# A change to a kernel

A Trainium2 kernel in raw Bass. Each change is traced through the code before it is run; then its result is given, and at the end why.

## The inputs

From the reference program:

~~~python
D_MODEL = 1024
BATCH = 1
SEQ = 256
DEPTH = 1
CHUNK = 64
GLA_HEADS = 4
GLA_DK = 64
GLA_DV = 128
GLA_GATE_RANK = 16
GLA_TAU = 16.0
ATT_HEADS = 8
ATT_DH = 64
IDX_HEADS = 8
IDX_DH = 32
TOPK_MAX = 256
Q_BLOCK = CHUNK
REL_BUCKETS = 32
REL_MAX_DIST = 128
N_GROUPS = 4
EXPERTS_PER_GROUP = 8
N_EXPERTS = N_GROUPS * EXPERTS_PER_GROUP
EXPERT_TOPK = 2
D_EXPERT = 128
EPS = 1e-6
GLA_QK_W = GLA_HEADS * GLA_DK
GLA_V_W = GLA_HEADS * GLA_DV
ATT_W = ATT_HEADS * ATT_DH
IDX_Q_W = IDX_HEADS * IDX_DH
SPLITS = (GLA_QK_W, GLA_QK_W, GLA_V_W, GLA_V_W, GLA_GATE_RANK, ATT_W, ATT_W, ATT_W, IDX_Q_W, IDX_DH, IDX_HEADS, D_MODEL, D_MODEL)
D_IN = 2 * GLA_QK_W + 2 * GLA_V_W + GLA_GATE_RANK + 3 * ATT_W + IDX_Q_W + IDX_DH + IDX_HEADS + 2 * D_MODEL
DEPTH_2 = 2
N_A_LAYERS = DEPTH_2 // 2
N_B_LAYERS = DEPTH_2 - N_A_LAYERS
D_FF = 2816
D_RNN = 1344
N_LRU_BLOCKS = 16
LRU_BLOCK = D_RNN // N_LRU_BLOCKS
CONV_WIDTH = 4
LRU_C = 8.0
N_HEADS = 16
HEAD_DIM = 64
Q_BLOCK_2 = 128
def setup_inputs(seed=0):
    out = dict(first_inputs(seed))
    for name, value in second_inputs(seed + 1).items():
        if name != "x":
            out[name + "_2"] = value
    return out
def setup_inputs(seed=0):
    import zlib
    import numpy as np
    out = dict(_drawn_inputs(seed))
    spreads = {}
    factors = {'g_gla': 4.161,
     'g_q': 8.0,
     'g_k': 8.0,
     'b_re': 8.0,
     'rg_b_a_2': 21.656,
     'rg_b_x_2': 8.0,
     'rel_bias': 3.267,
     'b_rg': 6.391,
     'ffn1_post_g_2': 2.727,
     'ffn2_post_g_2': 3.395,
     'kv_norm_g_2': 2.914}
    for name, (base, spread) in spreads.items():
        noise = np.random.default_rng([zlib.crc32(name.encode()), seed]).standard_normal(out[name].shape)
        drawn = base * np.exp(spread * noise) if base else spread * noise
        out[name] = jnp.asarray(drawn.astype(out[name].dtype))
    for name, factor in factors.items():
        out[name] = (out[name] * factor).astype(out[name].dtype)
    return out
~~~

## The kernel

This version passes the check below. Parts that the changes do not touch are left out, as marked.

~~~python
from contextlib import ExitStack
import numpy as np
import concourse.bass as bass
from concourse import mybir
F32 = mybir.dt.float32
F32R = mybir.dt.float32r
I32 = mybir.dt.int32
ALU = mybir.AluOpType
ACT = mybir.ActivationFunctionType
AX_X = mybir.AxisListType.X
P = 128
D = 1024
T = 256
NT = T // P
KT = D // P
CH = 64
EPS = 1e-6
RING = 6
PIECE = 1024
WID = 512
C_QA, C_KA, C_VA, C_RA, C_AL = 0, 256, 512, 1024, 1536
C_QB, C_KB, C_VB, C_QI, C_KI, C_WI, C_GA = 1552, 2064, 2576, 3088, 3344, 3376, 3384
MIXW = C_GA
D_IN = C_GA + 2 * D
E_N = 32
FF = 2816
FT = FF // P
RNN = 1344
NB, BW = 16, 84
RB, RN, RG = 112, 3, 4
BAND = ((0, 168), (0, 336), (112, 336))
BAND_AT = (0, 168, 448)
# ... lines 33 to 47 left out
        lo, hi = CONST[name]
# ... lines 49 to 61 left out
    for at in (0, 32, 64, 96):
# ... lines 63 to 84 left out
class Plan:
# ... lines 86 to 94 left out
    def step(self, i):
        return 2 if i + 1 < len(self.real) and not self.real[i + 1] else 1
def ffn_flags(n):
    return [True, True, False] + [True] * (3 * n - 2)
PLAN = Plan()
# ... lines 100 to 116 left out
RG_CHUNKS = [(RNN * z + c * WID, min(WID, RNN - c * WID)) for z in (1, 0) for c in range(3)]
HID0 = {"moe": 0, "ffn0": E_N, "ffn1": E_N + FT, "ffn2": E_N + 2 * FT, "ffn3": E_N + 3 * FT}
# ... lines 119 to 121 left out
def two_blocks(nc, A, consts, out):
    with ExitStack() as ctx:
# ... lines 124 to 127 left out
        def over(name, cols, dt, home, at, parts=P):
# ... lines 129 to 131 left out
        ps = ctx.enter_context(nc.psum_tensor("ps", [P, 8, 512], F32))
        raw = sb("raw", [RING, PIECE])
        w_hi = sb("w_hi", [RING, PIECE], F32R)
        w_lo = sb("w_lo", [RING, PIECE], F32R)
        x_res = sb("x_res", [NT, D])
        diag = sb("diag", [NT, P])
        rb = sb("rb", [T])
        xT_both = sb("xT_both", [2, KT, T], F32R)
        xT_hi, xT_lo = xT_both[:, 0], xT_both[:, 1]
        hid_hi = sb("hid_hi", [2, T], F32R)
        hid_lo = sb("hid_lo", [2, T], F32R)
        hid_sil = sb("hid_sil", [4, T])
        hid, sil = hid_sil[:, 0:2, :], hid_sil[:, 2:4, :]
# ... lines 145 to 156 left out
        lo_done = sem("lo_done")
        used = sem("used")
# ... lines 159 to 166 left out
        norm_rb = sem("norm_rb")
        norm_tr = sem("norm_tr")
        gate_scaled = sem("gate_scaled")
# ... lines 170 to 172 left out
        norm_hi = sem("norm_hi")
        xT_ready = sem("xT_ready")
        silu_done = sem("silu_done")
        hid_mul = sem("hid_mul")
        hid_scl = sem("hid_scl")
        hid_cmb = sem("hid_cmb")
        hid_hi_ok = sem("hid_hi_ok")
        hid_ready = sem("hid_ready")
# ... lines 181 to 189 left out
        def sig(name):
            if name not in names:
                names[name] = sem(name)
            return names[name]
        def C(name, rows=P):
            lo, hi = CONST[name]
            return con[0:rows, lo:hi]
        ident = C("ident")
        def ar(at, n, parts=P):
            return arena[0:parts, at:at + n]
        small_at = [0]
        def sm(n):
            at = small_at[0]
# ... lines 203 to 209 left out
        S_BR = sm(36)
        S_SSQ = sm(2)
        S_RSTD = sm(2)
        S_SQRT = sm(2)
        S_YSQRT = sm(2)
        S_WARM = sm(1)
# ... lines 216 to 229 left out
        def s_(at, n=1, parts=P):
            return small[0:parts, at:at + n]
# ... lines 232 to 260 left out
        wr_hi = sb("wr_hi", [KT, 36], F32R)
        wr_lo = sb("wr_lo", [KT, 36], F32R)
        strip_dram = nc.dram_tensor("strip_dram", (8, 384), F32, kind="Internal")
        comb_dram = nc.dram_tensor("comb_dram", (E_N, T), F32, kind="Internal")
        comb_b = ar(0, E_N * T).rearrange("p (e t) -> p e t", e=E_N)
        R_ = E_N * T
        lg = ar(R_, 72).rearrange("p (t c) -> p t c", t=NT)
        combT = ar(R_ + 96, 256)
        lgT = ar(R_ + 1700, 256, 36)
# ... lines 270 to 317 left out
        RB_AT = {1: 1, 2: 2, 4: 3, 5: 4, 7: 5, 8: 6}
# ... lines 319 to 325 left out
        def slot_view(buf, s, kn, cw, parts=P):
            return buf[0:parts, s, 0:kn * cw].rearrange("p (k c) -> p k c", k=kn)
# ... lines 328 to 336 left out
        def col_piece(ph, w, f):
            if ph == "moe":
                return w.rearrange("e (p k) c -> e p k c", p=P)[bass.ds(f, 1)].rearrange("e p k c -> (e p) k c")
            return w.rearrange("(p k) (f c) -> p k f c", p=P, c=P)[:, :, bass.ds(f, 1), :].rearrange("p k f c -> p k (f c)")
        def row_piece(ph, w, f):
            if ph == "moe":
                return w[bass.ds(f, 1)].rearrange("e p c -> (e p) c")
            return w.rearrange("(f p) c -> f p c", p=P)[bass.ds(f, 1)].rearrange("f p c -> (f p) c")
        @block.sync
        def _(sp):
            def piece(i, dst, src, w=None, slot_i=None):
                if w is not None:
                    sp.wait_ge(lo_done, w)
                elif i >= RING:
                    sp.wait_ge(lo_done, i - RING + 1)
                s = (i if slot_i is None else slot_i) % RING
                sp.dma_start(dst(s), src).then_inc(raw_in[s], 16)
            sp.dma_start(con[:, 0:P + 1], consts[:, 0:P + 1]).then_inc(sig("ident_in"), 16)
            for t in range(NT):
                sp.dma_start(x_res[:, t, :], x2[:, t, :]).then_inc((x_in, sig("x1_in"))[t], 16)
# ... lines 357 to 365 left out
            def feed_forward(ph, n):
                wg, wu, wd = moe_w if ph == "moe" else ffn_w[ph]
                b = PLAN.start[ph]
                def square(s):
                    return slot_view(raw, s, KT, P)
                def flat(s):
                    return raw[:, s, :]
                def step(f, last=False):
                    piece(b + 3 * f, square, col_piece(ph, wg, f))
# ... lines 375 to 383 stand in the diff
                    for j in range(2):
                        srcs += [col_piece(ph, wg, fs[j + 1]), col_piece(ph, wu, fs[j + 1]), row_piece(ph, wd, fs[j])]
                    for j in range(6):
                        piece(None, flat if j % 3 == 2 else square, srcs[j], w=w[j], slot_i=b + 6 + j)
                piece(b + 3 * n, flat, row_piece(ph, wd, n - 1))
            w_in = A["w_in"][0]
            for i, (k0, kn) in enumerate(A_KS):
# ... lines 391 to 393 left out
            for c0 in IN_COLS:
                for k0 in range(0, KT, 2):
                    piece(i, lambda s: slot_view(raw, s, 2, WID), chunk_src(w_in, c0, WID, k0, 2))
                    i += 1
                    if i == 6:
                        sp.dma_start(con[:, P + 1:CN], consts[:, P + 1:CN]).then_inc(const_in, 16)
# ... lines 400 to 425 left out
            for t in range(NT):
                for h in range(2):
                    r = slice(h * WID, (h + 1) * WID)
                    sp.wait_ge(x_ready, X_FINAL + 2 * t + h + 1)
                    sp.dma_start(out2[:, t, r], x_res[:, t, r]).then_inc(sig("out_done"), 16)
            sp.wait_ge(sig("out_done"), 64)
        @block.gpsimd
        def _(pool):
# ... lines 434 to 441 left out
            pool.wait_ge(used, 3)
# ... lines 443 to 461 left out
            pool.wait_ge(sig("strip_out"), 16)
            for h in range(8):
                pool.dma_start(bias_rev[:, h, :], bass.AP(strip_dram, 384 * h, [[1, P], [1, T]]))\
                    .then_inc(sig("bias_in"), 16)
# ... lines 466 to 474 stand in the diff
                    pool.wait_ge(post_used, j)
                pool.dma_start(g_post[:], posts[j % 3][j // 3:j // 3 + 1, :].broadcast_to([P, D])).then_inc(post_in, 16)
                if j == 3:
                    pool.wait_ge(sig("fc_ok"), 1)
                    pool.dma_start(fk[64:65, :, :], fn).then_inc(sig("fk_rows"), 16)
                    pool.dma_start(fk[65:66, :, :], C("rows", 16)).then_inc(sig("fk_rows"), 16)
                if j == 4:
                    pool.wait_ge(used, PLAN.start["q"])
                    pool.dma_start(fq[64:65, :, :], C("rows", 16)).then_inc(sig("fq_rows"), 16)
                    pool.dma_start(fq[65:66, :, :], fc).then_inc(sig("fq_rows"), 16)
                if j == 0:
# ... lines 486 to 488 left out
                    for name, w in (("rg_w_a_2", rg_wa), ("rg_w_x_2", rg_wx)):
                        v = A[name][0].rearrange("(g b) i o -> b i g o", b=4)
                        for blk in range(4):
                            for i in range(RN):
                                lo_, hi_ = max(blk * BW, i * RB), min((blk + 1) * BW, (i + 1) * RB)
                                if lo_ < hi_:
                                    at = BAND_AT[i] + blk * BW - BAND[i][0]
# ... lines 496 to 501 left out
        def _(pe):
            def mm3(o, a_hi, a_lo, b_hi, b_lo, start, stop):
                pe.matmul(o, a_hi, b_hi, start=start, stop=False)
                pe.matmul(o, a_hi, b_lo, start=False, stop=False)
                return pe.matmul(o, a_lo, b_hi, start=False, stop=stop)
            zeros = con[:, CONST["adm"][0] + P:CONST["adm"][0] + 2 * P]
            def keep_warm(n, bank, add_zeros=False, cols=T):
                for _ in range(n):
                    pe.matmul(ps[:, bank, 0:cols], zeros if add_zeros else ident, con[:, 0:cols], start=not add_zeros,
                              stop=not add_zeros)
            WARM = {1: (2, 2, 8), 2: (0, 0, 0), 3: (2, 2, 0), 4: (2, 3, 2), 5: (2, 3, 2), 7: (2, 3, 2), 8: (2, 3, 2)}
            def norm_group(n, t, g):
                if n == 0:
                    pe.wait_ge((x_in, sig("x1_in"))[t], 16)
                elif g == 0 and (n < 3 or t and n != 6):
                    pe.wait_ge(x_part, X_PART[n] + t * (n < 3))
                else:
                    pe.wait_ge(x_ready, X_AT[n] - 1 + t)
                v = x_res[:, t, :].rearrange("p (c k) -> p k c", k=KT)
                for k in range(4):
                    m = pe.transpose(ps[:, 4 + 2 * t + g, k * P:(k + 1) * P], v[:, 4 * g + k, :], ident)
                m.then_inc(norm_tr, 1)
# ... lines 524 to 528 left out
            def norm(n):
                for t in range(NT):
                    norm_tile(n, t)
                if n in WARM:
                    keep_warm(WARM[n][2], 3)
            def spread(n, bank):
                pe.wait_ge(norm_diag, 2 * RB_AT[n])
                for t in range(NT):
                    m = pe.matmul(ps[:, bank, t * P:(t + 1) * P], C("ones"), diag[:, t, :], start=True, stop=True)
                m.then_inc(sig("rb_ps"), 1)
            def token_major(i, bank, k0, kn, cw, first, last, kslot=None, xT=(xT_hi, xT_lo)):
                s = i % RING
                pe.wait_ge(lo_done, i + 1)
# ... lines 542 to 548 left out
                m.then_inc(used, PLAN.step(i))
# ... lines 550 to 554 left out
            def channel_major(s, o, step, xT=(xT_hi, xT_lo)):
                hi, lo = slot_view(w_hi, s, KT, P), slot_view(w_lo, s, KT, P)
                for k in range(KT):
                    m = mm3(o, hi[:, k, :], lo[:, k, :], xT[0][:, k, :], xT[1][:, k, :], k == 0, k == KT - 1)
                m.then_inc(used, step)
            def channel_major_wide(s, bank, step, both):
# ... lines 561 to 568 left out
                m.then_inc(used, step)
            def first_pair(n, i, outs, steps):
                views = [(slot_view(w_hi, (i + z) % RING, KT, P), slot_view(w_lo, (i + z) % RING, KT, P)) for z in range(2)]
                norm_tile(n, 0)
                keep_warm(WARM[n][1], 7)
                for z in range(2):
                    pe.wait_ge(lo_done, i + z + 1)
                for g in range(2):
                    norm_group(n, 1, g)
                keep_warm(WARM[n][2], 3)
                for g in range(2):
                    pe.wait_ge(norm_hi, 4 * n + 3 + g)
                    for z, (hi, lo) in enumerate(views):
                        for k in range(4 * g, 4 * g + 4):
                            pe.matmul(outs[z], hi[:, k, :], xT_hi[:, k, :], start=k == 0, stop=False)
                            pe.matmul(outs[z], lo[:, k, :], xT_hi[:, k, :], start=False, stop=False)
                pe.wait_ge(xT_ready, 4 * (n + 1))
                for z, (hi, lo) in enumerate(views):
# ... lines 587 to 593 stand in the diff
                    s = (b + 3 * par) % RING
                    pe.wait_ge(lo_done, i + 1)
                    channel_major_wide(s, 4 + par, 1, both)
                    if between:
                        between()
                    pe.wait_ge(lo_done, i + 2)
                    channel_major_wide((s + 1) % RING, 6 + par, 1, both)
                def up_narrow(i, par, step):
                    s = (b + 3 * par) % RING
                    xT = (both[:, 0], both[:, 1])
                    pe.wait_ge(lo_done, i + 1)
                    channel_major(s, ps[:, 4 + par, 0:T], 1, xT)
                    pe.wait_ge(lo_done, i + 2)
                    channel_major((s + 1) % RING, ps[:, 6 + par, 0:T], step, xT)
                def down(hc, i, par, first, last, s=None, tiles=range(NT)):
                    if s is None:
                        s = (b + 3 * (1 - par) + 2) % RING
                    pe.wait_ge(hid_ready, hc)
                    pe.wait_ge(lo_done, i + 1)
                    for t in tiles:
                        c = slice(t * P, (t + 1) * P)
                        for h in range(2):
                            r = slice(h * WID, (h + 1) * WID)
# ... lines 617 to 633 stand in the diff
                f = n - 2
                up(None, f * 3 + b, 0)
                down(f + c0, f * 3 + b + 2, 1, False, False)
                up_narrow(f * 3 + b + 3, 1, 1)
                s = (b + 3 * n) % RING
                down(c0 + n - 1, b + 3 * n - 1, 0, False, False, tiles=(0,))
# ... lines 640 to 657 left out
            def qk_transposes(z, bank):
                for a4 in range(4):
                    for t in range(NT):
                        c0 = (C_QB, C_KB)[z] + a4 * P
# ... lines 662 to 667 left out
            for t in range(NT):
                pe.wait_ge(xT_ready, 2 * t + 2)
                for i, (k0, kn) in enumerate(A_KS):
                    pe.wait_ge(lo_done, i + 1)
# ... lines 672 to 675 left out
                    if t:
                        m.then_inc(used, 1)
# ... lines 678 to 717 left out
            for a2 in range(2):
                for t in range(NT):
                    at = 4 * a2 + 2 * t
# ... lines 721 to 798 left out
            def branch(j):
# ... lines 800 to 802 left out
                bank = ((2, 0), (6, 4))[z][h]
# ... lines 804 to 836 left out
            def out_half(k, t):
                i = PLAN.start["out"] + k
                s = i % RING
                c = slice(t * P, (t + 1) * P)
                pe.wait_ge(lo_done, i + 1)
                for h in range(2):
                    r = slice(h * WID, (h + 1) * WID)
                    m = mm3(ps[:, 2 * t + h, :], xT_hi[:, k, c], xT_lo[:, k, c], w_hi[:, s, r], w_lo[:, s, r],
                            k == 0, k == KT - 1)
                if t:
                    m.then_inc(used, 1)
                elif k == KT - 1:
                    m.then_inc(sig("out0_done"), 1)
# ... lines 850 to 852 left out
            for t in range(NT):
                out_half(0, t)
            mix_transposes(1)
            for k in (1, 2, 3):
                for t in range(NT):
                    out_half(k, t)
# ... lines 859 to 894 stand in the diff
                if g:
                    pe.wait_ge(sig("r_done"), RN * g)
                for j in range(RN):
                    at = RNN + (RN * g + j) * RB
                    for t in range(NT):
# ... lines 900 to 902 left out
            def gate_transposes(g):
# ... lines 904 to 908 left out
                for j in range(RN):
                    at = (RN * g + j) * RB
# ... lines 911 to 914 left out
            def rg_gates(g):
# ... lines 916 to 918 left out
                for z, w, ready in ((0, rg_wa, "r_ps"), (1, rg_wx, "i_ps")):
# ... lines 920 to 923 left out
                    for j in range(RN):
                        terms = ((0, 1), (1, 0, 2), (2, 1))[j]
                        for i in terms:
                            c1 = min(BAND[i][1], (j + 1) * RB)
                            at = BAND_AT[i] + j * RB - BAND[i][0]
# ... lines 929 to 931 left out
            def rg_out(g, tiles=range(RN), tokens=range(NT)):
                pe.wait_ge(sig("rgm_ok"), g + 1)
                for j in tiles:
# ... lines 935 to 937 left out
                    pe.wait_ge(lo_done, i + 1)
# ... lines 939 to 944 left out
                    if 1 in tokens:
                        m.then_inc(used, 1)
# ... lines 947 to 956 left out
            views = [(slot_view(w_hi, (PLAN.start["rgin"] + q) % RING, 2, WID),
                      slot_view(w_lo, (PLAN.start["rgin"] + q) % RING, 2, WID)) for q in range(4)]
            def rounded(t, g):
                pe.wait_ge(norm_hi, 4 * 3 + 2 * t + g + 1)
                for q in (2 * g, 2 * g + 1):
                    pe.wait_ge(lo_done, PLAN.start["rgin"] + q + 1)
                    for k in range(2):
                        for w in views[q]:
                            pe.matmul(ps[:, t, :], xT_hi[:, 2 * q + k, t * P:(t + 1) * P], w[:, k, :],
                                      start=q == 0 and k == 0 and w is views[q][0], stop=False)
# ... lines 967 to 1133 left out
        def _(act):
# ... lines 1135 to 1139 left out
            def hi(i, cols=PIECE, parts=P):
                if i >= len(PLAN.real) or not PLAN.real[i]:
                    return
                act.wait_ge(raw_in[i % RING], 16 * PLAN.real[i])
                if i >= RING:
                    act.wait_ge(used, i - RING + 1)
                act.activation(w_hi[0:parts, i % RING, 0:cols], raw[0:parts, i % RING, 0:cols], ACT.Copy)\
                    .then_inc(hi_done, PLAN.step(i))
            def gained(n, groups=range(4)):
                for j in groups:
# ... lines 1150 to 1154 left out
                    m.then_inc(norm_hi, 1)
# ... lines 1156 to 1161 left out
            def norm(n, ahead=None):
# ... lines 1163 to 1186 left out
            def spread(n, bank):
                act.wait_ge(sig("rb_ps"), RB_AT[n])
                act.activation(rb[:], ps[:, bank, 0:T], ACT.Copy).then_inc(norm_rb, 1)
            def sqrt_table():
                act.activation(s_(S_WARM), C("eps"), ACT.Sqrt)
            def silu(count, par):
                act.wait_ge(gate_scaled, count)
                act.activation(sil[:, par, :], sil[:, par, :], ACT.Silu).then_inc(silu_done, 1)
            def hi_at(s, w_raw, w_used):
                act.wait_ge(raw_in[s], w_raw)
                act.wait_ge(used, w_used)
# ... lines 1198 to 1210 stand in the diff
                        for j in range(3):
                            off = 3 * par + 3 + j
                            s = (b + off) % RING
                            fill = 16 * PLAN.real[b + 6 + off]
                            hi_at(s, h8 + (fill - 16), i0 + (off - RING + 1))
                        silu(act.snap(f + (c0 + par + 1)), par)
                f = n - 2
                for i in (b + 3 * f + 3, b + 3 * f + 4, b + 3 * f + 5):
                    hi(i)
                silu(c0 + f + 1, f % 2)
                f = n - 1
                hi(b + 3 * n)
                silu(c0 + f + 1, f % 2)
                for i in range(b + 3 * n + 1, b + 3 * n + 1 + 3):
                    hi(i)
            def y_squares(j, w, half):
                sqrt_table()
                for t in range(NT):
                    if t == 0:
                        act.wait_ge(y0_done, half)
                    else:
                        act.wait_ge(used, w)
# ... lines 1233 to 1250 left out
            def evict(c, dst, f=ACT.Copy):
                act.wait_ge(used, 3 + 4 * c)
# ... lines 1253 to 1258 left out
            act.wait_ge(used, 3)
# ... lines 1260 to 1332 left out
            act.activation(s_(S_SP, RT, RB), s_(S_SP, RT, RB), ACT.Exp).then_inc(sig("lam_exp"), 1)
# ... lines 1334 to 1342 left out
            def softmax(h, logit, mins, sums, pbuf, sg, at=0):
                for t in range(NT):
                    c = slice(0, P) if t == 0 else slice(P, 3 * P)
                    act.wait_ge(sig(sg), 2 * (at + h) + t + 1)
# ... lines 1347 to 1349 left out
            def pt_copy(h, src_sg, dst, nbuf, sg, pv_sg, bank, at=0):
                act.wait_ge(sig(src_sg), at + h + 1)
                if h >= nbuf:
                    act.wait_ge(sig(pv_sg), at + h - nbuf + 1)
                act.activation(dst[:, h % nbuf, :], ps[:, bank, 0:384], ACT.Copy).then_inc(sig(sg), 1)
# ... lines 1355 to 1376 left out
            mix_split(0)
            his(53, 54)
            mix_split(1)
            his(55, 56, 57, 58)
            hi(PLAN.start["moe"])
# ... lines 1382 to 1403 stand in the diff
            feed_forward("ffn0", FT)
            y_squares(0, PLAN.start["rgin"], 2)
            norm(3, PLAN.start["rgin"] + 3)
            def rg_his(first, last):
                for q in range(first, last + 1):
# ... lines 1409 to 1413 left out
            def rg_evict(c):
                act.wait_ge(used, PLAN.start["rgin"] + sum(len(k_groups(RG_CHUNKS[q][1])) for q in range(c + 1)))
                if c == 0:
                    act.wait_ge(norm_rstd, R_AT[3])
                c0, cw = RG_CHUNKS[c]
# ... lines 1419 to 1430 left out
            def rg_decays(g):
# ... lines 1432 to 1436 left out
                for j in range(RN):
                    sp_ = s_(S_SP + RN * g + j, 1, RB)
                    act.activation(av[:, j, :], gr[:, j, :], ACT.Exp, scale=sp_).then_inc(act_chain, 1)
# ... lines 1440 to 1446 left out
            def rg_hidden(g):
                act.wait_ge(sig("mul_ok"), g + 1)
                if g == 2:
                    act.wait_ge(used, PLAN.start["rgout"])
                act.activation(m_hi[g], hv[g % 2], ACT.Copy).then_inc(sig("rgm_hi"), 1)
# ... lines 1452 to 1557 left out
        def _(dve):
# ... lines 1559 to 1563 left out
            def lo(i, cols=PIECE, parts=P):
                if i >= len(PLAN.real) or not PLAN.real[i]:
                    return
                dve.wait_ge(hi_done, i + 1)
                s = i % RING
                dve.tensor_tensor(w_lo[0:parts, s, 0:cols], raw[0:parts, s, 0:cols], w_hi[0:parts, s, 0:cols].bitcast(F32),
                                  ALU.subtract).then_inc(lo_done, PLAN.step(i))
# ... lines 1571 to 1595 left out
            def norm(n, ahead=(), first=()):
# ... lines 1597 to 1600 left out
                for j in range(4):
                    t, g = j // 2, j % 2
                    dve.wait_ge(norm_hi, 4 * n + j + 1)
# ... lines 1604 to 1608 left out
                    m.then_inc(xT_ready, 1)
# ... lines 1610 to 1614 left out
                if n != 6:
                    for t in range(NT):
                        row_rsqrt(s_(S_RSTD + t), s_(S_SSQ + t), s_(S_SQRT + t), norm_ssq, norm_sqrt, norm_rstd,
                                  R_AT[n] - 1 + t)
                        if n in RB_AT:
                            dve.tensor_scalar(diag[:, t, :], ident, s_(S_RSTD + t), None, ALU.mult).then_inc(norm_diag, 1)
            def scale_gate(w_used, par, bank, both=None):
                if both is None:
                    dve.wait_ge(used, w_used)
                    dve.tensor_tensor(sil[:, par, :], ps[:, bank, 0:T], rb[:], ALU.mult).then_inc(gate_scaled, 1)
                    return
                dve.wait_ge(used, w_used)
                dve.tensor_reduce(sil[:, par, :], ps[:, bank, :].rearrange("p (a t) -> p t a", a=2), AX_X, ALU.add)\
# ... lines 1628 to 1634 stand in the diff
                    beside()
                dve.wait_ge(hid_scl, cnt)
                if e is not None:
                    dve.tensor_tensor(sil[:, par, :], sil[:, par, :], comb_b[:, bass.ds(e, 1), :].rearrange("p e t -> p (e t)"),
                                      ALU.mult).then_inc(hid_cmb, 1)
                    dve.wait_ge(hid_cmb, cmb)
                if both is None:
                    dve.wait_ge(used, w_used)
                    dve.tensor_tensor(hid[:, par, :], sil[:, par, :], ps[:, bank, 0:T], ALU.mult).then_inc(hid_mul, 1)
                else:
                    dve.wait_ge(used, w_used)
                    dve.tensor_reduce(hid[:, par, :], ps[:, bank, :].rearrange("p (a t) -> p t a", a=2), AX_X, ALU.add)\
                        .then_inc(up_sum, 1)
# ... lines 1648 to 1683 stand in the diff
                            off = 3 * par + 3 + j
                            lo_at((b + off) % RING, i0 + (off + 1))
                            if j == 1:
                                scale_gate(i0 + (3 * par + 1), par, 4 + par, dve.snap(f + (w0 + par)))
                        c = dve.snap(f + (c0 + par + 1))
                        e = dve.snap(f + par) if moe else None
# ... lines 1690 to 1693 left out
            def residual(w, first):
                for t in range(NT):
                    if t == 0:
                        dve.wait_ge(first, 1)
                    else:
                        dve.wait_ge(used, w)
# ... lines 1700 to 1705 left out
            def post_norm(j, w, y0, half):
# ... lines 1707 to 1709 left out
                for t in range(NT):
                    if t == 0:
                        dve.wait_ge(y0_done, y0)
                    else:
                        dve.wait_ge(used, w)
# ... lines 1715 to 1840 left out
            dve.tensor_tensor(wr_lo[:], w_r, wr_hi[:].bitcast(F32), ALU.subtract).then_inc(sig("wr_ok"), 1)
# ... lines 1842 to 1904 left out
            def oa_remainder(z):
                dve.wait_ge(sig("oaT_hi"), z + 1)
                r = slice(4 + 2 * z, 6 + 2 * z)
                dve.tensor_tensor(xT_lo[:, r, :].rearrange("p k t -> p (k t)"), ps[:, 5, :],
                                  xT_hi[:, r, :].rearrange("p k t -> p (k t)").bitcast(F32), ALU.subtract).then_inc(sig("oaT_ok"), 1)
# ... lines 1910 to 1923 left out
            for h in range(2):
                r = slice(h * WID, (h + 1) * WID)
                dve.wait_ge(evicted, 8 + h)
                dve.wait_ge(used, B + 2 * (h + 1))
# ... lines 1928 to 1931 left out
            def mix(h):
                r = slice(h * WID, (h + 1) * WID)
                dve.wait_ge(evicted, 10 + h)
                dve.wait_ge(used, B + 4 + 2 * (h + 1))
# ... lines 1936 to 1952 left out
            lo(PLAN.start["moe"])
            lo(PLAN.start["moe"] + 1)
            residual(PLAN.start["moe"], sig("out0_done"))
            norm(1)
            for q in (3, 4):
# ... lines 1958 to 1964 stand in the diff
            el = lg[:, :, 4:36].rearrange("p t (g e) -> p t g e", g=4)
            def v2(i, n, at=0):
                return rt[i][:, 0:16].rearrange("p (t c) -> p t c", t=NT)[:, :, at:at + n]
            def bc(ap, n):
                return ap.unsqueeze(2).broadcast_to([P, NT, n])
            prio4 = C("prio")[:, 0:4].unsqueeze(1).broadcast_to([P, NT, 4])
# ... lines 1971 to 1978 left out
            dve.tensor_tensor(v2(0, 4), gl, bc(gmax, 4), ALU.subtract).then_inc(sig("rt_g"), 1)
# ... lines 1980 to 1989 left out
            link(dve.tensor_reduce(v1, eg, AX_X, ALU.max))
            o1, o2 = v2(9, 8), v2(12, 8)
            first_of(o1, eg, v1, prio8, 8, v2(13, 8), tb)
            link(dve.scalar_tensor_tensor(v2(14, 8), o1, NEG, eg, ALU.mult, ALU.add))
# ... lines 1994 to 1999 stand in the diff
            link(dve.tensor_scalar(w1, d, 1.0, None, ALU.add))
            link(dve.tensor_tensor(w1, w1, rt[2][:, 0:2], ALU.mult))
            link(dve.reciprocal(w1, w1))
            link(dve.tensor_tensor(w2_, w1, d, ALU.mult))
            link(dve.tensor_tensor(o1, o1, bc(w1, 8), ALU.mult))
            link(dve.tensor_tensor(o2, o2, bc(w2_, 8), ALU.mult))
            link(dve.tensor_tensor(o1, o1, o2, ALU.add))
            for t in range(NT):
                m = dve.tensor_tensor(rt[18 + t][:, 0:32].rearrange("p (g e) -> p g e", g=4),
# ... lines 2009 to 2015 stand in the diff
            def softplus():
                y, s1, s2, acc = (s_(S_SP, RT, RB), s_(S_TMP, RT, RB), s_(S_TMP + 32, RT, RB), s_(S_TMP + 64, RT, RB))
                dve.wait_ge(sig("lam_exp"), 1)
                link(dve.tensor_scalar(s2, y, 2.0, None, ALU.add))
# ... lines 2020 to 2238 left out
~~~

## The check

Each version is built for the chip and then run in the instruction-level simulator with its race detector on. The run must end, and the outputs must be finite and agree with the reference within bounds. A version can fail by a data race, a semaphore race, a deadlock, NaN or inf, wrong values, a read of memory that it has not written, or a refusal by the build. The simulator fills memory that was never written with NaN and refuses most reads of bytes that still belong to an earlier tile.

## Change 1, to the kernel above

~~~diff
--- before.py
+++ after.py
@@ -375,9 +375,17 @@
                     piece(b + 3 * f + 1, square, col_piece(ph, wu, f))
                     if f:
                         piece(b + 3 * f + 2, flat, row_piece(ph, wd, f - 1))
-                step(0)
-                step(1)
-                with sp.Fori(1, n // 2) as g:
+                if ph == "moe":
+                    for f in range(4):
+                        at = b + (0, 3, 5, 7)[f]
+                        piece(at, square, col_piece(ph, wg, f))
+                        piece(at + 1, square, col_piece(ph, wu, f))
+                    for f in range(3):
+                        piece(b + 9 + f, flat, row_piece(ph, wd, f))
+                else:
+                    step(0)
+                    step(1)
+                with sp.Fori(2 if ph == "moe" else 1, n // 2) as g:
                     w = [sp.snap(g * 6 + (b + j - RING + 1)) for j in range(6)]
                     fs = [sp.snap(g * 2 - 1), sp.snap(g * 2), sp.snap(g * 2 + 1)]
                     srcs = []
@@ -466,9 +474,9 @@
             pool.wait_ge(sig("combT_ok"), 1)
             pool.dma_start(comb_dram.ap(), combT[0:E_N, :]).then_inc(sig("comb_out"), 16)
             pool.wait_ge(sig("comb_out"), 16)
-            for e0 in range(2, E_N, 10):
-                pool.dma_start(comb_b[:, e0:e0 + 10, :],
-                               bass.AP(comb_dram, e0 * T, [[0, P], [T, 10], [1, T]])).then_inc(sig("comb_in"), 16)
+            for e0, en in ((2, 4), (6, 12), (18, 14)):
+                pool.dma_start(comb_b[:, e0:e0 + en, :],
+                               bass.AP(comb_dram, e0 * T, [[0, P], [T, en], [1, T]])).then_inc(sig("comb_in"), 16)
             posts = [A["ffn1_post_g_2"], A["mix_post_g_2"], A["ffn2_post_g_2"]]
             for j in range(6):
                 if j:
@@ -587,7 +595,7 @@
                     for k in range(KT):
                         m = pe.matmul(outs[z], hi[:, k, :], xT_lo[:, k, :], start=False, stop=k == KT - 1)
                     m.then_inc(used, steps[z])
-            def feed_forward(ph, n, after_first, between, after_second=None, both=xT_both, norm_n=None):
+            def feed_forward(ph, n, begin, between, after_second=None, both=xT_both, norm_n=None):
                 b = PLAN.start[ph]
                 c0 = HID0[ph]
                 def up(f, i, par, between=None):
@@ -617,17 +625,20 @@
                             m = mm3(ps[:, 2 * t + h, :], hid_hi[:, par, c], hid_lo[:, par, c],
                                     w_hi[:, s, r], w_lo[:, s, r], first, last)
                     m.then_inc(used if 1 in tiles else sig("half_down") if not last else y0_done, 1)
-                if norm_n is None:
-                    up_narrow(b, 0, PLAN.step(b + 1))
+                if ph == "moe":
+                    begin()
+                    for f in range(3):
+                        down(c0 + f + 1, b + 9 + f, f % 2, f == 0, False, s=(b + 9 + f) % RING)
                 else:
-                    first_pair(norm_n, b, (ps[:, 0, 0:T], ps[:, 1, 0:T]), (1, PLAN.step(b + 1)))
-                if after_first:
-                    after_first()
-                up(1, b + 3, 1, between)
-                if after_second:
-                    after_second()
-                down(c0 + 1, b + 5, 0, True, False)
-                with pe.Fori(2, n - 2, 2) as f:
+                    if norm_n is None:
+                        up_narrow(b, 0, PLAN.step(b + 1))
+                    else:
+                        first_pair(norm_n, b, (ps[:, 0, 0:T], ps[:, 1, 0:T]), (1, PLAN.step(b + 1)))
+                    up(1, b + 3, 1, between)
+                    if after_second:
+                        after_second()
+                    down(c0 + 1, b + 5, 0, True, False)
+                with pe.Fori(4 if ph == "moe" else 2, n - 2, 2) as f:
                     for par in range(2):
                         up(None, f * 3 + (b + 3 * par), par)
                         down(f + (c0 + par), f * 3 + (b + 3 * par + 2), 1 - par, False, False)
@@ -859,36 +870,80 @@
             pe.wait_ge(sig("mixT_ok"), 2)
             for t in range(NT):
                 out_half(4, t)
-            for t in range(NT):
-                for k in (5, 6, 7):
-                    out_half(k, t)
-            norm(1)
-            pe.wait_ge(xT_ready, 8)
-            pe.wait_ge(sig("wr_ok"), 1)
-            for k in range(KT):
-                m = mm3(ps[0:36, 1, 0:T], wr_hi[:, k, :], wr_lo[:, k, :], xT_hi[:, k, :], xT_lo[:, k, :],
-                        k == 0, k == KT - 1)
-            m.then_inc(sig("router_ps"), 1)
+            for k in (5, 6, 7):
+                out_half(k, 0)
+            out_half(5, 1)
+            out_half(6, 1)
+            for g in range(2):
+                norm_group(1, 0, g)
+            out_half(7, 1)
+            def routed(k, xT, w, start, stop):
+                return pe.matmul(ps[0:36, 2, 0:T], w[:, k, :], xT[:, k, :], start=start, stop=stop)
+            def moe_begin():
+                b = PLAN.start["moe"]
+                views = [(slot_view(w_hi, (b + z) % RING, KT, P), slot_view(w_lo, (b + z) % RING, KT, P)) for z in range(2)]
+                keep_warm(WARM[1][1], 7)
+                for g in range(2):
+                    norm_group(1, 1, g)
+                keep_warm(WARM[1][2], 3)
+                pe.wait_ge(sig("wr_ok"), 1)
+                for z in range(2):
+                    pe.wait_ge(lo_done, b + z + 1)
+                def rounded(g):
+                    for z, (hi, lo) in enumerate(views):
+                        for k in range(4 * g, 4 * g + 4):
+                            pe.matmul(ps[:, z, 0:T], hi[:, k, :], xT_hi[:, k, :], start=k == 0, stop=False)
+                            pe.matmul(ps[:, z, 0:T], lo[:, k, :], xT_hi[:, k, :], start=False, stop=False)
+                for g in range(2):
+                    pe.wait_ge(norm_hi, 4 + 3 + g)
+                    for k in range(4 * g, 4 * g + 4):
+                        routed(k, xT_hi, wr_hi, k == 0, False)
+                        routed(k, xT_hi, wr_lo, False, False)
+                    if g == 0:
+                        rounded(0)
+                pe.wait_ge(xT_ready, 8)
+                for k in range(KT):
+                    m = routed(k, xT_lo, wr_hi, False, k == KT - 1)
+                m.then_inc(sig("router_ps"), 1)
+                rounded(1)
+                logit_transposes()
+                for z, (hi, lo) in enumerate(views):
+                    for k in range(KT):
+                        m = pe.matmul(ps[:, z, 0:T], hi[:, k, :], xT_lo[:, k, :], start=False, stop=k == KT - 1)
+                    m.then_inc(used, (1, PLAN.step(b + 1))[z])
+                def one_up(i, bank):
+                    pe.wait_ge(lo_done, i + 1)
+                    channel_major(i % RING, ps[:, bank, 0:T], 1)
+                one_up(b + 3, 5)
+                spread(1, 2)
+                one_up(b + 4, 7)
+                one_up(b + 5, 4)
+                combine_transposes()
+                one_up(b + 6, 6)
+                combine_rows()
+                pe.wait_ge(gate_scaled, 2)
+                one_up(b + 7, 5)
+                pe.wait_ge(hid_mul, 2)
+                one_up(b + 8, 7)
+                pe.wait_ge(sig("comb01_ok"), 1)
             def logit_transposes():
                 pe.wait_ge(sig("lgT_ok"), 1)
                 for t in range(NT):
-                    m = pe.transpose(ps[:, 0, 64 * t:64 * t + 36], lgT[:, t * P:(t + 1) * P], ident[0:36, 0:36])
+                    m = pe.transpose(ps[:, 3, 64 * t:64 * t + 36], lgT[:, t * P:(t + 1) * P], ident[0:36, 0:36])
                 m.then_inc(sig("logits_ps"), 1)
             def combine_transposes():
-                keep_warm(5, 1)
+                pe.wait_ge(norm_rb, RB_AT[1])
                 pe.wait_ge(sig("comb_ok"), 1)
                 for t in range(NT):
                     m = pe.transpose(ps[0:E_N, 2, t * P:(t + 1) * P], rt[18 + t][:, 0:E_N], ident)
                 m.then_inc(sig("combT_ps"), 1)
-                pe.wait_ge(norm_rb, RB_AT[1])
+            def combine_rows():
                 pe.wait_ge(sig("combT_ok"), 1)
                 for e in range(2):
                     m = pe.matmul(ps[:, 3, e * T:(e + 1) * T], C("first", E_N)[:, e * P:(e + 1) * P], combT[0:E_N, :],
                                   start=True, stop=True)
                 m.then_inc(sig("comb01_ps"), 1)
-                keep_warm(8, 1)
-                pe.wait_ge(sig("comb01_ok"), 1)
-            feed_forward("moe", E_N, logit_transposes, lambda: spread(1, 3), combine_transposes)
+            feed_forward("moe", E_N, moe_begin, None)
             feed_forward("ffn0", FT, None, lambda: spread(2, 3), norm_n=2)
             def rec_transposes(g):
                 pe.wait_ge(evicted, EV_RG + (1, 2, 2, 3)[g])
@@ -1198,13 +1253,13 @@
                 act.activation(w_hi[:, s, :], raw[:, s, :], ACT.Copy).then_inc(hi_done, 1)
             def feed_forward(ph, n):
                 b, c0 = PLAN.start[ph], HID0[ph]
-                for f in (0, 1):
+                for f in (0, 1) if ph != "moe" else ():
                     for i in (b + 3 * f + 3, b + 3 * f + 4, b + 3 * f + 5)[0 if f else AHEAD[ph]:]:
                         hi(i)
                     if f == 0 and ph in SPREAD:
                         spread(SPREAD[ph], 3)
                     silu(c0 + f + 1, f)
-                with act.Fori(2, n - 2, 2) as f:
+                with act.Fori(4 if ph == "moe" else 2, n - 2, 2) as f:
                     i0 = act.snap(f * 3 + b)
                     h8 = act.snap(f * 8)
                     for par in range(2):
@@ -1382,22 +1437,38 @@
             hi(PLAN.start["moe"] + 1)
             sqrt_table()
             norm(1)
+            M = PLAN.start["moe"]
+            hi(M + 3)
+            hi(M + 4)
             act.wait_ge(sig("router_ps"), 1)
-            act.activation(lgT, ps[0:36, 1, 0:T], ACT.Copy).then_inc(sig("lgT_ok"), 1)
-            for q in (3, 4, 5):
-                hi(PLAN.start["moe"] + q)
+            act.activation(lgT, ps[0:36, 2, 0:T], ACT.Copy).then_inc(sig("lgT_ok"), 1)
+            hi(M + 5)
+            act.activation(s_(S_WARM), C("eps"), ACT.Exp)
             act.wait_ge(sig("rt_g"), 1)
             for t in range(NT):
                 act.activation(rt[1][:, 8 * t:8 * t + 4], rt[0][:, 8 * t:8 * t + 4], ACT.Exp,
                                accum_out=rt[2][:, t:t + 1]).then_inc(sig("rt_e"), 1)
+            hi(M + 6)
             act.wait_ge(sig("rt_d"), 1)
             act.activation(rt[11][:, 0:2], rt[10][:, 0:2], ACT.Exp).then_inc(sig("rt_e"), 1)
-            spread(1, 3)
+            spread(1, 2)
+            hi(M + 7)
             act.wait_ge(sig("combT_ps"), 1)
             act.activation(combT[0:E_N, :], ps[0:E_N, 2, 0:T], ACT.Copy).then_inc(sig("combT_ok"), 1)
+            hi(M + 8)
+            silu(1, 0)
+            silu(2, 1)
             act.wait_ge(sig("comb01_ps"), 1)
             act.activation(comb_b[:, 0:2, :].rearrange("p e t -> p (e t)"), ps[:, 3, :], ACT.Copy)\
                 .then_inc(sig("comb01_ok"), 1)
+            hi(M + 9)
+            hi(M + 10)
+            silu(3, 0)
+            hi(M + 11)
+            hi(M + 12)
+            silu(4, 1)
+            hi(M + 13)
+            hi(M + 14)
             feed_forward("moe", E_N)
             sqrt_table()
             norm(2, PLAN.start["ffn0"] + 3)
@@ -1628,7 +1699,21 @@
                     .then_inc(gate_sum, 1)
                 dve.wait_ge(gate_sum, both)
                 dve.tensor_tensor(sil[:, par, :], sil[:, par, :], rb[:], ALU.mult).then_inc(gate_scaled, 1)
-            def hidden(w_silu, w_used, par, e, cnt, cmb, bank, beside=None, both=None):
+            def unweighted(f, w_used, bank):
+                dve.wait_ge(silu_done, f + 1)
+                dve.tensor_tensor(sil[:, f, :], sil[:, f, :], rb[:], ALU.mult).then_inc(hid_scl, 1)
+                dve.wait_ge(hid_scl, f + 1)
+                dve.wait_ge(used, w_used)
+                dve.tensor_tensor(hid[:, f, :], sil[:, f, :], ps[:, bank, 0:T], ALU.mult).then_inc(hid_mul, 1)
+            def weighted(f):
+                dve.wait_ge(hid_mul, f + 1)
+                dve.tensor_tensor(hid[:, f, :], hid[:, f, :], comb_b[:, f, :], ALU.mult).then_inc(hid_cmb, 1)
+                dve.wait_ge(hid_cmb, f + 1)
+                dve.tensor_copy(hid_hi[:, f, :], hid[:, f, :]).then_inc(hid_hi_ok, 1)
+                dve.wait_ge(hid_hi_ok, f + 1)
+                dve.tensor_tensor(hid_lo[:, f, :], hid[:, f, :], hid_hi[:, f, :].bitcast(F32), ALU.subtract)\
+                    .then_inc(hid_ready, 1)
+            def hidden(w_silu, w_used, par, e, cnt, cmb, bank, beside=None, both=None, free=None):
                 dve.wait_ge(silu_done, w_silu)
                 dve.tensor_tensor(sil[:, par, :], sil[:, par, :], rb[:], ALU.mult).then_inc(hid_scl, 1)
                 if beside:
@@ -1648,36 +1733,56 @@
                     dve.wait_ge(up_sum, both)
                     dve.tensor_tensor(hid[:, par, :], sil[:, par, :], hid[:, par, :], ALU.mult).then_inc(hid_mul, 1)
                 dve.wait_ge(hid_mul, cnt)
+                if free is not None:
+                    dve.wait_ge(used, free)
                 dve.tensor_copy(hid_hi[:, par, :], hid[:, par, :]).then_inc(hid_hi_ok, 1)
                 dve.wait_ge(hid_hi_ok, cnt)
                 dve.tensor_tensor(hid_lo[:, par, :], hid[:, par, :], hid_hi[:, par, :].bitcast(F32), ALU.subtract)\
                     .then_inc(hid_ready, 1)
             def feed_forward(ph, n, norm_n, beside=None, low=False):
                 b, c0, moe = PLAN.start[ph], HID0[ph], ph == "moe"
-                w0 = c0 - 2 * list(HID0).index(ph)
-                pre = 2 if moe else 0
+                w0 = c0 - 2 * list(HID0).index(ph) - 3
                 def step(f, pieces, beside=None):
                     for i in pieces[:2]:
                         lo(i)
                     if f == 0:
                         dve.wait_ge(norm_rb, RB_AT[norm_n])
                     banks = (0, 1) if low and f == 0 else (4 + f % 2, 6 + f % 2)
-                    wide = w0 + f if 0 < f < n - 1 else None
+                    wide = w0 + f if (3 if moe else 0) < f < n - 1 else None
                     scale_gate(b + 3 * f + 1, f % 2, banks[0], wide)
                     for i in pieces[2:]:
                         lo(i)
                     c = c0 + f + 1
                     hidden(c, b + 3 * f + 2, f % 2, f if moe else None, c, f + 1, banks[1], beside, wide)
-                if pre:
-                    step(0, [b + 5])
+                if moe:
+                    dve.wait_ge(norm_rb, RB_AT[1])
+                    scale_gate(b + 1, 0, 0)
+                    scale_gate(b + 4, 1, 5)
+                    lo(b + 7)
+                    unweighted(0, b + 3, 1)
+                    unweighted(1, b + 5, 7)
+                    lo(b + 8)
+                    lo(b + 9)
+                    dve.wait_ge(sig("comb01_ok"), 1)
+                    weighted(0)
+                    weighted(1)
+                    lo(b + 10)
+                    scale_gate(b + 6, 0, 4)
+                    lo(b + 11)
+                    dve.wait_ge(sig("comb_in"), 16)
+                    hidden(3, b + 7, 0, 2, 3, 3, 6, free=b + 10)
+                    lo(b + 12)
+                    scale_gate(b + 8, 1, 5)
+                    lo(b + 13)
+                    hidden(4, b + 9, 1, 3, 4, 4, 7, free=b + 11)
+                    lo(b + 14)
+                    dve.wait_ge(sig("comb_in"), 48)
                 else:
                     step(0, [b + 3, b + 4, b + 5][AHEAD[ph]:])
-                step(1, [b + 6, b + 7, b + 8])
+                    step(1, [b + 6, b + 7, b + 8])
                 if beside:
                     beside()
-                if moe:
-                    dve.wait_ge(sig("comb_in"), 48)
-                with dve.Fori(2, n - 2, 2) as f:
+                with dve.Fori(4 if moe else 2, n - 2, 2) as f:
                     i0 = dve.snap(f * 3 + b)
                     for par in range(2):
                         for j in range(3):
@@ -1958,7 +2063,7 @@
                 lo(PLAN.start["moe"] + q)
             dve.wait_ge(sig("logits_ps"), 1)
             for t in range(NT):
-                m = dve.scalar_tensor_tensor(lg[:, t, :], ps[:, 0, 64 * t:64 * t + 36], s_(S_RSTD + t), s_(S_BR, 36),
+                m = dve.scalar_tensor_tensor(lg[:, t, :], ps[:, 3, 64 * t:64 * t + 36], s_(S_RSTD + t), s_(S_BR, 36),
                                              ALU.mult, ALU.add)
             link(m)
             gl = lg[:, :, 0:4]
@@ -1994,6 +2099,7 @@
             link(dve.tensor_reduce(vv2, v2(14, 8), AX_X, ALU.max))
             first_of(o2, v2(14, 8), vv2, prio8, 8, v2(13, 8), tb)
             dve.tensor_tensor(rt[10][:, 0:2], vv2, v1, ALU.subtract).then_inc(sig("rt_d"), 1)
+            lo(PLAN.start["moe"] + 5)
             dve.wait_ge(sig("rt_e"), 3)
             d = rt[11][:, 0:2]
             w1, w2_ = rt[15][:, 0:2], rt[15][:, 8:10]
@@ -2009,7 +2115,7 @@
                                       o1[:, t].unsqueeze(1).broadcast_to([P, 4, 8]),
                                       v2(4, 4)[:, t].unsqueeze(2).broadcast_to([P, 4, 8]), ALU.mult)
             m.then_inc(sig("comb_ok"), 1)
-            dve.wait_ge(sig("comb01_ok"), 1)
+            lo(PLAN.start["moe"] + 6)
             feed_forward("moe", E_N, 1)
             residual(PLAN.start["ffn0"], y0_done)
             norm(2, ahead=(PLAN.start["ffn0"] + 3,))
~~~

### Trace

1. Hunks in order.
 - SP: moe pieces b..b+8 become gate/up of experts 0-3 (b+2 unreal), b+9..b+11 the down weights 0-2; Fori starts at 2.
 - Pool: `comb_in` DMAs resized to experts 2-5, 6-17, 18-31, still +16 each.
 - PE `feed_forward`: the moe path calls `begin()`, then three downs; Fori starts at 4.
 - PE out/norm(1)/router: tile-0 transposes precede `out_half(7, 1)`; router in bank 2, logits in bank 3, ups in banks 5, 7, 4, 6, 5, 7; `spread(1, 2)`.
 - ACT: new order of `hi`, exps, `silu` up to M+14; Fori starts at 4.
 - DVE: `unweighted`, `weighted`, `free=`, `w0` minus 3, `comb_in` waited at 16 and then 48, `lo` calls moved.

2. Pieces. At g=2, w[0] = 12+b-5 = b+7, which is i-RING+1 for i=b+12; fs=[3,4,5], so b+12/b+13 are gate4/up4 and b+14 is down3. PE at f=4 runs `up` on b+12 and `down` on b+14 in slot (b+2)%6 with c0+4. At f=30 (n-2) the tail forms are unchanged. The order matches.

3. ACT and DVE loop entry. ACT at f=4: off=3 gives i=b+15, and the straight code ends at `hi(M+14)`. h8=32, so h8+fill-16 is one fill (16) more than at f=2, and six more pieces are one per slot. DVE ends at `lo(b+14)` and the loop takes i0+4 = b+16 for off 3 on `lo_done`, the same convention. `w0` for moe is -3, so f=4 gives 1, the first wide sum. Moe now has 27 wide steps (4..30); ffn0 has w0=32-2-3=27 and f=1 gives 28. The counts agree.

4. Do the early tile-0 transposes harm `out_half(7, 1)`? That call reads `xT_hi[:, 7, 128:256]`, while ACT rewrites tokens 0:128 after `norm_tr`. The tile-0 readers, `out_half(5..7, 0)`, were issued earlier on PE, and the Trainium skill on TensorE says matmuls start and complete in program order. `out0_done` fires at k=7, t=0, before the `x_part`/`x_ready` waits, so residual tile 0 can run. The residual's increments are left out.

5. PSUM at the start of moe. Banks 2 and 3 held out tile 1; `norm_group(1, 1, 1)` waits on `x_ready` for tile 1, before `keep_warm(.., 3)` and `routed`. Banks 0 and 1 are likewise free. The router in bank 2 sums hi*hi, lo*hi and hi*lo, with one start at k=0. ACT reads bank 2 before `lgT_ok`, which PE waits for before any later write of bank 2. The logits in bank 3 are read by DVE before `comb_ok`, which precedes `combine_rows` through `combT_ok`. `combine_transposes` waits on `norm_rb` before it reuses bank 2. No conflict there.

6. Counters and banks of the ups. `used` goes b+1, b+3, then b+4 (bank 5), b+5 (7), b+6 (4), b+7 (6), b+8 (5), b+9 (7). The second use of bank 5 waits for `gate_scaled` 2, after DVE read gate1; the second use of bank 7 waits for `hid_mul` 2, after up1 was read. `unweighted(0, b+3, 1)` and `unweighted(1, b+5, 7)` read the right banks. Bank 5 previously held tile-0 transposes, covered by `xT_ready` 8.

7. Is there a cycle? ACT `hi(M+6)` needs `used` b+1, given after `logit_transposes`, whose `lgT_ok` ACT gave earlier. DVE's `lo(M+5)` needs only `hi(M+5)`, issued before `rt_g`. PE reaches `spread(1, 2)` after `lo(b+3)`, so ACT gets `rb_ps`. `combT_ps` follows `one_up(b+5)` and `comb_ok`, which needs `rt_e` 3; ACT supplies that before `spread`. `silu(1)` and `silu(2)` need `gate_scaled` 1 and 2, both before DVE's `lo(b+7)`; that needs `hi(M+7)`, issued before the `combT_ps` wait. `hi(M+9)` follows the comb01 copy, which DVE does not block. `hi(M+11)` needs `silu(3)`, whose `scale_gate(b+6, 0, 4)` comes before `lo(b+11)`. The chain ends without a loop.

8. Reuse of the hidden buffers. Expert 2 writes `hid_hi[:, 0]` after `used` b+10, which down 0 gives; expert 3 waits for b+11. The downs write banks 0-3: bank 1 was last read before `hid_ready` 1, bank 3 before `comb01_ok`. `hid_cmb` gets 1 and 2 from `weighted`, then 3 and 4 from `hidden`. These agree.

9. What does `dve.wait_ge(sig("comb_in"), 16)` prove? Pool runs
 `for e0, en in ((2, 4), (6, 12), (18, 14)):`
 `pool.dma_start(...).then_inc(sig("comb_in"), 16)`
 with no wait between iterations. All three DMAs are in flight on one semaphore that ends at 48. DVE then multiplies by `comb_b[:, 2]` and, a little later, `comb_b[:, 3]`, both written only by the first DMA. The old code waited for 48 alone, which only all three can meet. At 16 the level can be met by a mixture: the Trainium skill's DMA page says each of 16 engines adds 1 on its own, and that with two DMAs in flight on one semaphore the threshold can pass before the first has fully landed. It advises one semaphore per in-flight slot.

10. Could something else order it? One Pool queue does not: the same page says that completion is not FIFO and nothing orders DMAs across the 16 engines. The waits of `hidden(3, ...)` before the multiply are on `silu_done` and `hid_scl`; none involve `comb_in`. The wait at 48 comes after both uses. The printed code elsewhere gives each of the two loads of `x_res` its own semaphore, as `(x_in, sig("x1_in"))[t]` shows. Nothing closes this one.

11. Other new instructions. The `S_WARM` Exp is a table warm-up like the Sqrt one. All operands of `weighted` are SBUF on DVE; `unweighted` has one PSUM input. Both are legal.

12. Weighing. Slots, banks, counts and progress close. The intermediate `comb_in` wait at 16 is there on every schedule, since three unordered increments of 16 can feed it. The consequent read of `comb_b` is a data race too, but the ambiguous wait is met first, at the wait itself. The forecast is a semaphore race on `comb_in`; the remaining doubt is whether the detector treats DMAs of one queue as ordered.

Verdict before the run: it fails with a semaphore race (chance of passing: 17 in 100).

### Result

The version failed with a semaphore race.

~~~text
SemaphoreRace: DVE (I-7795) waits for semaphore $154 comb_in >= 16, which can be met by Pool (I-723) (incremented it to 16) and also by Pool (I-725) (incremented it to 48): on hardware the wait may pass after either.
~~~

## Trying a fix

Step 9 found this fault. The refused wait is DVE's (I-7795), `comb_in` ($154) >= 16, which Pool's I-723 (to 16) or I-725 (to 48) can meet. The load of experts 2 to 5 needs its own semaphore; the other two then total 32.

~~~diff
--- before.py
+++ after.py
@@ -477,5 +477,6 @@
             for e0, en in ((2, 4), (6, 12), (18, 14)):
                 pool.dma_start(comb_b[:, e0:e0 + en, :],
-                               bass.AP(comb_dram, e0 * T, [[0, P], [T, en], [1, T]])).then_inc(sig("comb_in"), 16)
+                               bass.AP(comb_dram, e0 * T, [[0, P], [T, en], [1, T]]))\
+                    .then_inc(sig("comb_first" if e0 == 2 else "comb_in"), 16)
             posts = [A["ffn1_post_g_2"], A["mix_post_g_2"], A["ffn2_post_g_2"]]
             for j in range(6):
@@ -1770,5 +1771,5 @@
                     scale_gate(b + 6, 0, 4)
                     lo(b + 11)
-                    dve.wait_ge(sig("comb_in"), 16)
+                    dve.wait_ge(sig("comb_first"), 16)
                     hidden(3, b + 7, 0, 2, 3, 3, 6, free=b + 10)
                     lo(b + 12)
@@ -1777,5 +1778,5 @@
                     hidden(4, b + 9, 1, 3, 4, 4, 7, free=b + 11)
                     lo(b + 14)
-                    dve.wait_ge(sig("comb_in"), 48)
+                    dve.wait_ge(sig("comb_in"), 32)
                 else:
                     step(0, [b + 3, b + 4, b + 5][AHEAD[ph]:])
~~~

Only the first load can raise `comb_first`, so 16 proves that experts 2 to 5 have landed; `comb_in` at 32 needs both remaining loads, and the loop starts at expert 4 after both waits. One more semaphore is allocated, and a left-out wait on `comb_in` at 48 would hang, though neither seems likely. The larger risk is a second fault in the reordered moe start that the first message hid; the recounted slots, banks and counters close. Chance of passing: 79 in 100.

The patched version passed the check.

The pass confirms that the split counts end the refusal and that the reordered moe start hid no second fault in the simulator; the patched version was not run on a chip. The patch cures the fault and keeps the early start on experts 2 and 3, at the price of one more semaphore. The forecast's doubt about a left-out wait on `comb_in` at 48 was a guess at lines not printed, and nothing hung.

## Why change 1 failed

The deciding rule comes from the message: a wait for a level that different, mutually unordered increments can meet is refused. The Trainium skill's page on DMA gives the hardware reason, which is that the engines of several transfers finish independently. Before the change, the same three increments were protected by the one wait for their full total.

On a chip, experts 2 and 3 could be multiplied by bytes of `comb_b` that had not landed. This follows from the skill page and was not run.

The trace in hindsight. The forecast was right, by the right cause. Steps 9 and 10 decided it, and both hold.

One phrase in step 3 rests on left-out lines: it places the wait of `lo_at` "on `lo_done`", but the body of `lo_at` is not printed, and the printed `lo` waits with `dve.wait_ge(hi_done, i + 1)`. Its number, b+16 for off 3, recounts correctly.

Step 12 doubted whether the detector treats DMAs of one queue as unordered; the message shows that for this wait it does. The pass of the patched version supports the closings of steps 2 to 8 in the simulator only.

To carry over. When a consumer is changed to wait for only part of what several in-flight DMAs deliver through one semaphore, check that every other DMA on that semaphore is ordered after the wait or after the completion of the part awaited. Without such an order, the level of that part does not show that its data has landed. Waiting for the full total, giving the part its own semaphore, or issuing the other DMAs only after a wait for the part's completion makes it sound.
